# A change to a kernel

A Trainium2 kernel in raw Bass. Each change is traced through the code before it is run; then its result is given, and at the end why.

## The inputs

From the reference program:

~~~python
D_MODEL = 1024
BATCH = 1
SEQ = 512
DEPTH = 2
CTX_LEN = 256
GRID_W = 64
RWKV_HEAD_DIM = 64
RWKV_DIM = D_MODEL
RWKV_HEADS = RWKV_DIM // RWKV_HEAD_DIM
DECAY_LORA = 64
ICLR_LORA = 64
GATE_LORA = 128
CONV_DIM = D_MODEL // 2
CONV_WIDTH = 31
SGU_DIM = D_MODEL // 2
SGU_GROUPS = 8
CHUNK = 128
D_FF = ((8 * D_MODEL // 3 + 255) // 256) * 256
N_BRANCH = 3
NORM_EPS = 1e-6
LN_EPS = 1e-5
GN_EPS = 64e-5
OFF_R = 0
OFF_K = OFF_R + RWKV_DIM
OFF_V = OFF_K + RWKV_DIM
OFF_WF = OFF_V + RWKV_DIM
OFF_WB = OFF_WF + DECAY_LORA
OFF_AF = OFF_WB + DECAY_LORA
OFF_AB = OFF_AF + ICLR_LORA
OFF_G = OFF_AB + ICLR_LORA
RWKV_COLS = OFF_G + GATE_LORA
OFF_CONV = RWKV_COLS
OFF_SGU = OFF_CONV + 2 * CONV_DIM
OFF_GATE = OFF_SGU + 2 * SGU_DIM
P_IN = OFF_GATE + N_BRANCH * D_MODEL
kernel_name = "hybrid_rwkv7_conformer_sgu_prefix_dit"
~~~

The reference program's inputs, by name, type and shape:

~~~text
x: float32 [1, 512, 1024]
c: float32 [1, 1024]
ctx: float32 [1, 256, 1024]
c_ctx: float32 [1024]
w_mod: float32 [2, 1024, 6144]
b_mod: float32 [2, 6144]
norm1_g: float32 [2, 1024]
norm2_g: float32 [2, 1024]
w_in: float32 [2, 1024, 8576]
rwkv_shift: float32 [2, 3, 3456]
rwkv_w0: float32 [2, 2, 1024]
rwkv_w_up: float32 [2, 2, 64, 1024]
rwkv_a0: float32 [2, 2, 1024]
rwkv_a_up: float32 [2, 2, 64, 1024]
rwkv_g_up: float32 [2, 128, 1024]
rwkv_k_k: float32 [2, 1024]
rwkv_k_a: float32 [2, 1024]
rwkv_r_k: float32 [2, 1024]
rwkv_gn_g: float32 [2, 1024]
rwkv_gn_b: float32 [2, 1024]
rwkv_out: float32 [2, 1024, 1024]
conv_dw: float32 [2, 31, 512]
conv_dw_b: float32 [2, 512]
conv_ln_g: float32 [2, 512]
conv_ln_b: float32 [2, 512]
conv_out: float32 [2, 512, 1024]
sgu_ln_g: float32 [2, 512]
sgu_ln_b: float32 [2, 512]
sgu_w: float32 [2, 8, 128, 128]
sgu_b: float32 [2, 8, 128]
sgu_out: float32 [2, 512, 1024]
w_merge: float32 [2, 1024, 1024]
ffn_w_in: float32 [2, 1024, 5632]
ffn_w_out: float32 [2, 2816, 1024]
final_norm_g: float32 [1024]
~~~

## The kernel

This version passes the check below. Parts that the changes do not touch are left out, as marked.

~~~python
import itertools
from contextlib import ExitStack
import numpy as np
import concourse.bass as bass
from concourse import mybir
ALU = mybir.AluOpType
ACT = mybir.ActivationFunctionType
F32 = mybir.dt.float32
P = 128
D = 1024
DEPTH = 2
CTX = 256
LAT = 512
T = CTX + LAT
GRID_W = 64
# ... lines 16 to 18 left out
NCH = T // C
CTX_CH = CTX // C
RD = D
CONV = D // 2
SGU = D // 2
CT = CONV // P
TAPS = 31
# ... lines 26 to 40 left out
H = C // 2
# ... lines 42 to 48 left out
for _name, _n in (("b_mod", 48), ("n1g", 8), ("n2g", 8), ("shift", 9), ("dw", CT * TAPS), ("dwb", CT),
                  ("clg", CT), ("clb", CT), ("slg", CT), ("slb", CT), ("fin", 8), ("vec", 18 * KT)):
# ... lines 51 to 53 left out
PP = {n: i for i, n in enumerate(
# ... lines 55 to 58 left out
H0, LW, LA, LG = 0, 8, 9, 10
# ... lines 60 to 64 left out
PB, BKT, UV = 32, 40, 44
XT_, X_, T_ = 48, 49, 50
# ... lines 67 to 78 left out
CU, CY, SU, SV, VTK = 37, 41, 45, 49, 53
G0 = 57
# ... lines 81 to 84 left out
H1, SGW, SGB, MTMP = 21, 25, 27, 53
ACT0 = 37
class Steps:
    def __init__(self, sem, names, turns=1):
        self.sem, self.names, self.turns = sem, list(names), turns
        self.index = {n: i for i, n in enumerate(self.names)}
        assert len(self.index) == len(self.names)
        self.k = 0
    def at(self, name, turn=0):
        return self.sem, turn * len(self.names) + self.index[name] + 1
    def mark(self, name):
        assert self.names[self.k] == name, (self.names[self.k], name)
        self.k = (self.k + 1) % len(self.names)
        return self.sem, 1
    def end(self, turn=0):
        return self.sem, (turn + 1) * len(self.names)
def names_lora():
    return dict(PE=["w", "a", "g", "pad"],
                A=["raw0", "raw1", "raw2", "act0", "act2"],
# ... lines 104 to 106 left out
HALVES = ((CTX, T), (0, CTX))
UP_ORDER = ((0, 0), (1, 1), (1, 0), (0, 1))
NLEV = 4
GRP = 4
NGRP = NCH // GRP
NTURNED = 13
LANDS = dict(mean=(1, 1), bonus=(1, 0), lw=(0, 0, 0, 1), la=(1, 1, 0, 0), kkn=(0, 0), var=(1, 1), gu=(0, 0))
# ... lines 114 to 142 left out
def weave(order, **streams):
    for letter in WEAVE.get(order, ""):
        next(streams[letter], None)
    for stream in streams.values():
        for _ in stream:
# ... lines 148 to 153 left out
        self.sem, self.per = sem, per
    def at(self, g, j=0):
        return self.sem, g * self.per + j + 1
def mod_thirds(l):
    return [1, 2, 3] if l == 0 else [4, 5]
MOD_ITEMS = 2 * KT
NORMS = {("norm1", 0): 0, ("norm2", 0): 1, ("norm1", 1): 2, ("norm2", 1): 3, ("final", 1): 4}
def branch_flow(l):
    mods = [(m, q) for m in mod_thirds(l) for q in range(MOD_ITEMS)]
    out, due = [], []
    def fill(n):
        for _ in range(n):
            if mods:
                m, q = mods.pop(0)
                out.append(f"m{m}.{q}")
                if q == MOD_ITEMS - 1:
                    due.append([2 if m != 3 else 99, m])
    def entry(name, n):
        out.append(name)
        for x in list(due):
            x[0] -= 1
            if x[0] == 0:
                out.append(f"t{x[1]}")
                due.remove(x)
        fill(n)
    for name in ("cb0", "ca0", "cb1", "ca1", "cb2", "su0", "su1", "su2", "su3", "ca2", "cb3", "sv0", "ca3", "sv1", "sv2", "sv3"):
        entry(name, 2)
    entry("smean", 8)
    entry("svar", 8)
    for j in range(CT):
        entry(f"tr{j}", 0)
    for j in range(CT):
        entry(f"sp{j}", 0)
    assert not mods
    return out + [f"t{m}" for _, m in due]
def merge_flow():
    out = ["g00", "p00", "cmean", "g10", "cvar", "g20", "p20", "g01", "p10", "p01", "g11", "g21", "p11", "p21"]
    for q in range(2, KT):
        out += [f"g0{q}", f"p0{q}", f"g1{q}", f"g2{q}", f"p1{q}", f"p2{q}"]
    return out
def flow_chunks(l):
    out = [n for n in branch_flow(l) if n[0] == "m" or n[:2] in ("cb", "ca", "su", "sv") and n != "svar"]
# ... lines 196 to 198 left out
def gates():
    return [n for n in merge_flow() if n[0] == "g"]
def parts_of_merge():
    return [n for n in merge_flow() if n[0] == "p"]
def names_branch(l):
    a = ["cb0", "cb1", "cb2"] + [f"su{j}" for j in range(CT)] + ["cb3"] + [f"sv{j}" for j in range(CT)]
    a += [f"ssq{j}" for j in range(CT)] + ["sln", "sr"] + [f"sn{j}" for j in range(CT)] + [f"tr{j}" for j in range(CT)]
    a += ["g00"] + [f"csq{j}" for j in range(CT)] + ["g10", "cln", "cr"] + [f"cs{j}" for j in range(CT)] + gates()[2:]
# ... lines 207 to 220 stand in the diff
    return dict(PE=[f"{x}{j}" for j in range(FT) for x in "gu"], A=[f"s{j}" for j in range(FT)], V=[f"a{j}" for j in range(FT)])
def conv_taps(l):
    reach = 15 if l % 2 == 0 else (LAT // GRID_W) - 1
    return [0] + [o for n in range(1, reach + 1) for o in (-n, n)]
def build(nc, x_in, c_in, w_stream, ups_in, par_in, const_in, scanmask_in, sgu_w_in, sgu_b_in, out):
    spill = nc.dram_tensor("x_spill", (P, KT * T), F32, kind="Internal").ap()
    ya_spill = nc.dram_tensor("ya_spill", (P, KT * T), F32, kind="Internal").ap()
    ya_v = ya_spill.rearrange("p (j t) -> p j t", t=T)
    with ExitStack() as st:
        def sem(name):
            return st.enter_context(nc.semaphore(name))
        arena = st.enter_context(nc.sbuf_tensor("arena", [P, NSLOT * T], F32))
# ... lines 233 to 236 left out
        mod = st.enter_context(nc.sbuf_tensor("mod", [P, 48 * 2], F32))
        a_mod = st.enter_context(nc.sbuf_tensor("a_mod", [P, 2 * 2 * KT], F32))
        psum = st.enter_context(nc.psum_tensor("psum", [P, 4, 1024], F32))
# ... lines 240 to 265 left out
        sk, sr, sv = (event(f"shifted_{n}", 4) for n in "krv")
        ll, le, kkm, kk = event("decay_sums", 2), event("decay_rest"), event("kk_max", 2), event("kk_ready")
        bb, bq, kd, kq, kkp, rp = (event(n, 2) for n in ("b", "bq", "kd", "kq", "kkp", "rp"))
        bon, bv = event("bonus_terms"), event("bonus_ready", 2)
        pm, xf, xi, xt = event("masked", 6), event("x_first", 2), event("x_start", 2), event("x_turned", 10)
        tk, uk = event("t_masked", 8), event("u_taken", 8)
        yc, ynr, yb, ya = event("y_centred", 2), event("y_scaled"), event("y_added"), event("y_gated", 2)
        zst, wst, gst, rst = (event(f"{n}_stored", NGRP) for n in ("z", "w", "g", "r"))
        us = [event(f"u_stored{d}", NGRP) for d in DIRS]
        ss = [event(f"state_stored{d}", NCH - 1) for d in DIRS]
# ... lines 276 to 281 stand in the diff
            phases[key] = ph
        lora_chunks = ["w", "a", "g", "pad"]
        res1_chunks, res2_chunks = [f"o{j}0" for j in range(KT)], [f"o{j}{n}" for j in range(KT) for n in range(3)]
        phase("mod", dict(PE=[f"m0.{q}" for q in range(MOD_ITEMS)]))
        phase("lora", names_lora(), DEPTH, lora_chunks)
        for l in range(DEPTH):
            phase(f"branch{l}", names_branch(l), 1, flow_chunks(l))
        phase("res1", names_out(1), DEPTH, res1_chunks)
# ... lines 290 to 292 left out
        modx, modt, modr = event("mod_copied"), event("mod_turned"), event("mod_ready", 2)
        sq, nsum, nln, nr = event("square", KT), event("square_sum"), event("norm_log"), event("norm_rsqrt")
        xn, hh = event("normed", KT), event("modulated", KT)
        order = ["mod"]
        for l in range(DEPTH):
            order += [f"lora{l}", f"pairs{l}", f"branch{l}", f"res1{l}", f"ffn{l}", f"res2{l}"]
        count = dict(mod=MOD_ITEMS)
# ... lines 300 to 310 left out
        def pairs_done(eng, l):
            eng.wait_ge(*ya.at(KT * (l + 1) - 1, 1))
            eng.wait_ge(*sv.at(KT * (l + 1) - 1, 3))
        def settle(eng):
            eng.sem_inc(s_settled, 1)
        def slot(n, a=0, b=T):
            return arena[:, n * T + a:n * T + b]
        def by_chunk(ap, c0=0):
# ... lines 319 to 325 left out
        def par_c(name, k=0, n=1):
            return par[:, PAR[name] + k:PAR[name] + k + n]
        def vec(name, p):
            k = PP[name] * KT + p
            return par_c("vec", k)
# ... lines 331 to 394 left out
        def cols(l):
            return 0 if l < DEPTH - 1 else CTX
        AFTER = (("norm1", 1), ("final", 1))
        NORM_FROM = {("norm2", 0): cols(0), ("norm1", 1): 0, ("norm2", 1): cols(1), ("final", 1): cols(1)}
        def branch_tiles(l):
            spare, rest = itertools.cycle((1, 2)), itertools.cycle((0, 1, 2))
            at = {}
            for name in branch_flow(l):
                if name[:2] == "ca":
                    at[name] = 0
                elif name[0] != "m" and not name[1:].isdigit():
                    at[name] = next(spare)
            for name in merge_flow():
                at[name] = 3 if name[0] == "c" else next(rest)
            return at
        def segs(c0):
            return ([(0, 0, CTX)] if c0 == 0 else []) + [(1, CTX, T)]
# ... lines 412 to 414 left out
        def project(eng, tile, lhs, rhs, c0, off, ready=None):
            mm = None
            for n, (a, b) in enumerate(halves(c0, off)):
                for k in range(len(lhs)):
                    if n == 0 and ready is not None:
                        eng.wait_ge(*ready(k))
                    mm = eng.matmul(psum[0:lhs[k].shape[-1], tile, a - off:b - off], lhsT=lhs[k], rhs=rhs[k][:, a:b],
                                    start=(k == 0), stop=(k == len(lhs) - 1), skip_group_check=True)
            return mm
        def chunk_blocks(n, k0=0, nk=8):
            s = n % 4
            return [ring[:, s * BW + k * P:s * BW + (k + 1) * P] for k in range(k0, k0 + nk)]
        def arrived(eng, key, q):
# ... lines 428 to 433 stand in the diff
        sgu_b = arena[:, SGB * T:SGB * T + CT * P]
        block = st.enter_context(nc.Block())
        @block.sync
        def _(sp):
            last = {}
            def pair_loads(l):
                base = chunk_base[f"pairs{l}"]
                used = (zk, zr, zv)
                def chunk(n):
                    if n >= 4:
                        sp.wait_ge(*used[(n - 4) % 3].at(KT * l + (n - 4) // 3, 1))
                    elif n in last:
# ... lines 446 to 464 left out
            def loads(key, names, freed):
                for q, name in enumerate(names):
# ... lines 467 to 470 left out
            first = phases["mod"]["PE"]
# ... lines 472 to 477 left out
            for l in range(DEPTH):
                S = phases["lora"]["PE"]
                loads(f"lora{l}", lora_chunks, lambda name: S.at(name, l))
# ... lines 481 to 486 left out
            for j in range(KT):
                sp.wait_ge(*xn.at(NORMS["final", 1], j))
                sp.dma_start(out[:, j:j + 1, :], arena[:, None, (H0 + j) * T + CTX:(H0 + j) * T + T]).then_inc(s_out, 16)
            sp.wait_ge(s_out, 16 * KT)
        @block.tensor
        def _(pe):
            freed = {}
            def take(tile, reader):
                if freed.get(tile):
                    pe.wait_ge(*freed[tile])
                freed[tile] = reader
            def mod_item(m, q, n, S, name, key):
# ... lines 499 to 506 left out
                mm.then_inc(*S.mark(name))
# ... lines 508 to 523 left out
            def first_phase():
                S = phases["mod"]["PE"]
                pe.wait_ge(*silu.at(0))
                for q in range(MOD_ITEMS):
                    mod_item(0, q, q, S, f"m0.{q}", "mod")
# ... lines 529 to 533 left out
            def lora_phase(l):
                n = NORMS["norm1", l]
                key, S = f"lora{l}", phases["lora"]["PE"]
                for q, name in enumerate(["w", "a", "g"]):
                    take(q, phases["lora"]["A"].at(f"raw{q}", l))
                    arrived(pe, key, q)
                    project(pe, q, chunk_blocks(q), hs, 0, 0, (lambda k: hh.at(n, k)) if q == 0 else None).then_inc(*S.mark(name))
                arrived(pe, key, 3)
                take(3, None)
                pe.matmul(psum[:, 3, 0:2], lhsT=chunk_blocks(3)[0], rhs=hs[0][:, 0:2], start=True,
                          stop=True).then_inc(*S.mark("pad"))
            def pair_phase(l):
                pe.wait_ge(*phases["lora"]["A"].at("raw0", l))
                y0 = cols(l)
# ... lines 548 to 608 left out
                def decay_tile(t, j):
                    yield from up_tile(t, "lw", lw, LW, 0, sw, j)
# ... lines 611 to 670 left out
                def turned(g, k):
# ... lines 672 to 674 left out
                    for n in range(4):
                        if k < 6:
                            src = bk_chunk(k // 3, 4 * (k % 3) + n)
                        elif k < 10:
# ... lines 679 to 732 left out
                def scan(p):
# ... lines 734 to 772 left out
                    def block(name):
# ... lines 774 to 780 left out
                        elif kind == "w":
# ... lines 782 to 813 left out
                    def add_y(c, terms):
# ... lines 815 to 817 left out
                        for h, left, right in terms:
                            mm = mm64(bank(b, head(h), a, a + C), left, right, (b, h) not in opened, True)
                            opened.add((b, h))
# ... lines 821 to 897 left out
            def branch_phase(l):
# ... lines 899 to 902 left out
                S, A, V, G = ph["PE"], ph["A"], ph["V"], ph["G"]
                c0 = cols(l)
                chunk = {name: n for n, name in enumerate(ph["chunks"])}
                ya_ = [slot(YA0 + j) for j in range(KT)]
                cv = [slot(CY + j) for j in range(CT)]
                sg = [slot(SU + j) for j in range(CT)]
                tiles = branch_tiles(l)
                for name in branch_flow(l):
                    kind, j = name[:2], name[-1]
                    if kind[0] == "m":
# ... lines 913 to 915 left out
                        mod_item(m, q, chunk[name], S, name, key)
                        continue
                    if kind[0] == "t" and kind != "tr":
                        mod_turn(int(kind[1]))
                        continue
                    tile = tiles[name]
# ... lines 922 to 925 left out
                    elif name == "smean":
                        take(tile, V.at(f"sc{CT - 1}"))
                        pe.wait_ge(*A.at(f"sv{CT - 1}"))
                        mm = project(pe, tile, [ones] * CT, [slot(SV + i) for i in range(CT)], c0, c0)
                    elif name == "svar":
                        take(tile, A.at("sr"))
                        pe.wait_ge(*A.at(f"ssq{CT - 1}"))
                        mm = project(pe, tile, [ones] * CT, [slot(H1 + i) for i in range(CT)], c0, c0)
                    elif kind == "tr":
                        take(tile, A.at(name))
                        pe.wait_ge(*A.at(f"sn{j}"))
                        for n in range((T - c0) // P):
                            a = c0 + n * P
                            mm = pe.matmul(psum[:, tile, n * P:n * P + P], lhsT=slot(SV + int(j), a, a + P), rhs=ident,
# ... lines 940 to 945 left out
                        for n in range((T - c0) // P):
                            for g in range(2):
                                mm = pe.matmul(psum[g * HD:g * HD + HD, tile, n * P:n * P + P],
                                               lhsT=arena[:, (VTK + int(j)) * T + n * P + g * HD:(VTK + int(j)) * T + n * P + g * HD + HD],
                                               rhs=sgu_w[:, (2 * int(j) + g) * P:(2 * int(j) + g + 1) * P],
                                               start=True, stop=True, skip_group_check=True)
                    mm.then_inc(*S.mark(name))
# ... lines 953 to 959 stand in the diff
                        pe.wait_ge(*A.at(f"csq{CT - 1}"))
                        take(3, A.at("cr"))
                        mm = project(pe, 3, [ones] * CT, [slot(CU + j) for j in range(CT)], c0, c0)
                    else:
                        tile, b, q = tiles[name], int(name[1]), name[2]
                        own = f"p2{q}" if name[:2] == "p1" else name
                        take(tile, A.at(name) if name[0] == "g" else V.at(name))
                        if name == "p00":
                            pe.wait_ge(s_back, 32 * (l + 1))
                        if name == "p10":
                            pe.wait_ge(*A.at(f"cs{CT - 1}"))
                        if name == "p20":
                            pe.wait_ge(*V.at(f"uv{CT - 1}"))
# ... lines 973 to 976 left out
                    mm.then_inc(*S.mark(name))
            def out_phase(which, l, mov, per, ready, norm):
                c0 = cols(l)
                ph = phases[which]
                S, V = ph["PE"], ph["V"]
                for j in range(KT):
                    tile = j % 3
                    take(tile, V.at(f"x{j}", l))
                    for n in range(per):
# ... lines 986 to 992 left out
                        mm.then_inc(*S.mark(f"o{j}{n}"))
# ... lines 994 to 998 left out
            def ffn_phase(l):
                ph = phases["ffn"]
                S, A, V = ph["PE"], ph["A"], ph["V"]
                c0, n = cols(l), NORMS["norm2", l]
                for i in range(2 * FT):
# ... lines 1004 to 1006 left out
                    project(pe, i % 4, chunk_blocks(i), hs, c0, c0, (lambda k: hh.at(n, k)) if i == 0 else None).then_inc(*S.mark(f"{x}{j}"))
            first_phase()
            for l in range(DEPTH):
# ... lines 1010 to 1012 left out
                last_of = [n for n in parts_of_merge() if n[1] != "0"]
                ready1 = lambda k: phases[f"branch{l}"]["G"].at([n for n in last_of if n[2] == str(k)][-1].replace("p", "m"))
# ... lines 1015 to 1018 left out
        def _(act):
# ... lines 1020 to 1026 left out
            def rsqrt(out_, in_, scale, bias, name_ln, name_exp, A):
                act.activation(out_, in_, ACT.Ln, bias=bias, scale=scale).then_inc(*A.mark(name_ln))
                act.wait_ge(*A.at(name_ln))
                act.activation(out_, out_, ACT.Exp, scale=-0.5).then_inc(*A.mark(name_exp))
# ... lines 1031 to 1041 left out
            def modulated(n, which, c0):
                for j in range(KT):
                    act.wait_ge(*xn.at(n, j))
                    for s, a, b in segs(c0):
                        shift = mod[:, 2 * (24 * which + j) + s:2 * (24 * which + j) + s + 1]
                        gain = a_mod[:, 2 * (KT * which + j) + s:2 * (KT * which + j) + s + 1]
                        ins = act.activation(slot(H0 + j, a, b), slot(H0 + j, a, b), ACT.Identity, bias=shift, scale=gain)
                    ins.then_inc(hh.sem, 1)
            def first_phase():
                S = phases["mod"]["PE"]
# ... lines 1052 to 1054 left out
                for q in range(5, MOD_ITEMS, 2):
                    act.wait_ge(*S.at(f"m0.{q - 4}"))
# ... lines 1057 to 1063 left out
                act.wait_ge(*S.at(f"m0.{MOD_ITEMS - 1}"))
# ... lines 1065 to 1067 left out
            def lora_phase(l):
                ph = phases["lora"]
                A, V, PE = ph["A"], ph["V"], ph["PE"]
                act.wait_ge(s_par, 16 * (l + 1))
                act.dma_start(spill, arena[:, X0 * T:(X0 + KT) * T]).then_inc(s_spill, 16)
                for n, name in enumerate(["w", "a", "g"]):
                    act.wait_ge(*PE.at(name, l))
                    act.activation(slot(T0 + n), psum[:, n, 0:T], ACT.Copy).then_inc(*A.mark(f"raw{n}"))
                act.wait_ge(*V.at("s0c", l))
                act.activation(slot(LW), slot(LW), ACT.Tanh).then_inc(*A.mark("act0"))
                act.wait_ge(*V.at("s2c", l))
                act.wait_ge(s_spill, 16 * (l + 1))
                act.activation(slot(LG), slot(LG), ACT.Sigmoid).then_inc(*A.mark("act2"))
            def pair_phase(l):
                act.wait_ge(*phases["lora"]["V"].end(l))
                y0 = cols(l)
                def rest(t):
# ... lines 1085 to 1205 left out
                    if prep:
                        act.wait_ge(*ex.at(g, 2))
                        for d, col in ((0, E - 1), (1, 0)):
                            k = EC + (g % 2) * 2 * NCH + d * NCH
                            ins = act.activation(arena[:, k:k + NCH, None], ext(d)[:, :, col:col + 1], ACT.Copy)
                        ins.then_inc(ec.sem, 1)
# ... lines 1212 to 1214 left out
                def side_work(p):
                    g = KT * l + p
                    for k in range(NTURNED):
                        act.wait_ge(*tr.at(g, k))
                        b = 6 + k % 2
                        if k < 6:
                            d, c = k // 3, 4 * (k % 3)
                            ins = act.activation(arena[:, BKT * T + (d * NCH + c) * P:BKT * T + (d * NCH + c + 4) * P], bank(b), ACT.Copy)
                        elif k < 10:
                            w = 4 * (k - 6)
                            n = min(4, NCH - w)
                            if n:
                                ins = act.activation(arena[side(1), UV * T + w * P:UV * T + (w + n) * P], bank(b, side(1)), ACT.Copy)
                            lo, hi = max(w, 1), min(w + 4, NCH + 1)
                            at = UV * T + (NCH + lo - 1) * P
                            ins = act.activation(arena[side(0), at:at + (hi - lo) * P], bank(b, side(0), (lo - w) * P, (hi - w) * P), ACT.Copy)
                        else:
                            c = GRP * (k - 10)
                            ins = act.activation(wk(c, b=GRP * P), bank(b), ACT.Copy)
                        ins.then_inc(bk.sem, 1)
                        yield
                    for i in range(NGRP):
                        act.wait_ge(*zg.at(g, i))
                        b = 6 + (NTURNED + i) % 2
                        for d in DIRS:
                            ins = act.activation(tok(UV, d, i * GRP, side(d), b=GRP * P), bank(b, side(d)), ACT.Copy)
                        ins.then_inc(zst.sem, 1)
                        yield
                def scan(p):
# ... lines 1244 to 1262 left out
                    for q in (0, 1):
                        ins = act.activation(quarter(q), arena[lanes(q), XT_ * T:XT_ * T + T].rearrange("p (n k) -> p n k", k=H), ACT.Copy)
                        if q:
                            ins.then_inc(xd.sem, 1)
# ... lines 1267 to 1300 left out
            def branch_phase(l):
                pairs_done(act, l)
                ph = phases[f"branch{l}"]
                A, V, PE = ph["A"], ph["V"], ph["PE"]
                c0 = cols(l)
                n = T - c0
                tiles = branch_tiles(l)
# ... lines 1308 to 1312 left out
                def gate(name):
                    k = gates().index(name)
                    act.wait_ge(*PE.at(name))
                    if k >= 3:
                        act.wait_ge(*V.at(gates()[k - 3].replace("g", "p")))
                    act.activation(slot(G0 + k % 3, c0), psum[:, tiles[name], 0:n], ACT.Sigmoid).then_inc(*A.mark(name))
                def sigmoid(j):
# ... lines 1320 to 1322 left out
                    act.activation(slot(G0 + j % 2, c0), psum[:, tiles[f"cb{j}"], 0:n], ACT.Sigmoid).then_inc(*A.mark(f"cb{j}"))
                def gelu(name, dst):
                    for j in range(CT):
                        act.wait_ge(*PE.at(f"{name}{j}"))
                        act.activation(slot(dst + j, c0), psum[:, tiles[f"{name}{j}"], 0:n], ACT.Gelu_apprx_tanh).then_inc(*A.mark(f"{name}{j}"))
# ... lines 1328 to 1337 left out
                for j in range(CT):
                    act.wait_ge(*V.at(f"sc{j}"))
                    act.activation(slot(H1 + j, c0), slot(SV + j, c0), ACT.Square).then_inc(*A.mark(f"ssq{j}"))
                act.wait_ge(*PE.at("svar"))
                rsqrt(slot(G0 + 2, c0), psum[:, tiles["svar"], 0:n], 1.0 / CONV, eps_c(1), "sln", "sr", A)
                for j in range(CT):
                    act.wait_ge(*V.at(f"sm{j}"))
                    act.activation(slot(SV + j, c0), slot(SV + j, c0), ACT.Identity, bias=par_c("slb", j), scale=par_c("slg", j)).then_inc(*A.mark(f"sn{j}"))
                for j in range(CT):
                    act.wait_ge(*PE.at(f"tr{j}"))
                    act.activation(slot(VTK + j, 0, n), psum[:, tiles[f"tr{j}"], 0:n], ACT.Copy).then_inc(*A.mark(f"tr{j}"))
                if l == 0:
                    copied(3)
                act.wait_ge(*V.at(f"u{CT - 1}"))
                gate("g00")
                for j in range(CT):
                    act.wait_ge(*V.at(f"cc{j}"))
                    act.activation(slot(CU + j, c0), slot(CY + j, c0), ACT.Square).then_inc(*A.mark(f"csq{j}"))
# ... lines 1356 to 1358 left out
                for j in range(CT):
                    act.wait_ge(*V.at(f"cn{j}"))
                    act.activation(slot(CY + j, c0), slot(CY + j, c0), ACT.Silu, bias=par_c("clb", j), scale=par_c("clg", j)).then_inc(*A.mark(f"cs{j}"))
# ... lines 1362 to 1371 left out
            def ffn_phase(l):
                ph = phases["ffn"]
                A, V, PE = ph["A"], ph["V"], ph["PE"]
                c0 = cols(l)
                for j in range(FT):
# ... lines 1377 to 1379 left out
                    act.activation(slot(YA0 + j % 2, c0), psum[:, 2 * j % 4, 0:T - c0], ACT.Silu).then_inc(*A.mark(f"s{j}"))
            first_phase()
            for l in range(DEPTH):
# ... lines 1383 to 1386 left out
                act.wait_ge(*modr.at(mod_thirds(l)[1], 1))
# ... lines 1388 to 1393 left out
        def _(dve):
            def mod_ready(m):
                third = m % MOD_TURNS
                if m == MOD_TURNS:
                    b, gain = const[:, C_EARLY:C_EARLY + 2 * KT], const[:, C_EARLY + 2 * KT:C_EARLY + 3 * KT]
                else:
                    dve.wait_ge(s_par, 16 * (m // MOD_TURNS + 1))
                    b = par[:, PAR["b_mod"] + 2 * KT * third:PAR["b_mod"] + 2 * KT * (third + 1)]
                    gain = par[:, PAR["n2g"]:PAR["n2g"] + KT] if third else par[:, PAR["n1g"]:PAR["n1g"] + KT]
                dve.wait_ge(*modt.at(m))
                dve.tensor_tensor(mod[:, 4 * KT * third:4 * KT * (third + 1)].rearrange("p (j s) -> p j s", s=2),
                                  bank(MOD_BANK[m], a=0, z=32).rearrange("p (j s) -> p j s", s=2),
                                  b[:, :, None].to_broadcast([P, 2 * KT, 2]), ALU.add).then_inc(modr.sem, 2 if third == 1 else 1)
                if third != 1:
                    dve.wait_ge(*modr.at(m, 0))
                    which, o = (0, 2 * KT) if third == 0 else (1, 2 * 4 * KT)
                    dve.scalar_tensor_tensor(
                        out=a_mod[:, 2 * KT * which:2 * KT * (which + 1)].rearrange("p (j s) -> p j s", s=2),
                        in0=mod[:, o:o + 2 * KT].rearrange("p (j s) -> p j s", s=2), scalar=1.0,
                        in1=gain[:, :, None].to_broadcast([P, KT, 2]), op0=ALU.add, op1=ALU.mult).then_inc(modr.sem, 1)
            def normed(n, c0):
                dve.wait_ge(*nr.at(n))
                for j in range(KT):
                    dve.tensor_tensor(slot(H0 + j, c0), slot(X0 + j, c0), slot(NT, c0), ALU.mult).then_inc(xn.sem, 1)
            def shift(V, l, raw, dst, w0, w1, w2, n0, n1, n2):
                dve.tensor_scalar(slot(dst), slot(raw), w1, None, ALU.mult).then_inc(*V.mark(n0))
                dve.wait_ge(*V.at(n0, l))
                for a, b in ((0, CTX), (CTX, T)):
                    ins = dve.scalar_tensor_tensor(out=slot(dst, a + 1, b), in0=slot(raw, a, b - 1), scalar=w0,
                                                   in1=slot(dst, a + 1, b), op0=ALU.mult, op1=ALU.add)
                ins.then_inc(*V.mark(n1))
                dve.wait_ge(*V.at(n1, l))
                for a, b in ((0, CTX), (CTX, T)):
                    ins = dve.scalar_tensor_tensor(out=slot(dst, a, b - 1), in0=slot(raw, a + 1, b), scalar=w2,
                                                   in1=slot(dst, a, b - 1), op0=ALU.mult, op1=ALU.add)
                ins.then_inc(*V.mark(n2))
            def lora_phase(l):
                ph = phases["lora"]
                A, V = ph["A"], ph["V"]
# ... lines 1433 to 1437 left out
            def pair_phase(l):
                dve.wait_ge(*phases["lora"]["A"].end(l))
                y0 = cols(l)
                def mul(ev, out, a, b):
                    dve.tensor_tensor(out, a, b, ALU.mult).then_inc(ev.sem, 1)
                dve.memset(ext(0)[:, :, 0:1], 1.0).then_inc(edge.sem, 1)
                dve.tensor_scalar(arena[:, OMK:OMK + KT], par_c("vec", PP["ka"] * KT, KT), -1.0, 1.0, ALU.mult, ALU.add).then_inc(omk.sem, 1)
# ... lines 1445 to 1447 left out
                def shifted(x, g, p, raw, done, rawslot, dst, j, whole):
# ... lines 1449 to 1453 left out
                    dve.scalar_tensor_tensor(out=slot(dst, a + 1, b), in0=slot(rawslot, a, b - 1), scalar=vec(f"{x}0", p),
                                             in1=slot(dst, a + 1, b), op0=ALU.mult, op1=ALU.add).then_inc(done.sem, 1)
                    yield
                    dve.wait_ge(*done.at(g, 2 * j))
                    dve.scalar_tensor_tensor(out=slot(dst, a, b - 1), in0=slot(rawslot, a + 1, b), scalar=vec(f"{x}2", p),
                                             in1=slot(dst, a, b - 1), op0=ALU.mult, op1=ALU.add).then_inc(done.sem, last)
                    yield
                def rest(t):
# ... lines 1462 to 1466 left out
                    def r_shift(j):
                        if prep:
                            yield from shifted("r", g, t, raw_r, sr, kr(g, 0, 1), R_, j, False)
# ... lines 1470 to 1501 left out
                    def r_scaled(d):
                        dve.wait_ge(*sr.at(g, 3))
# ... lines 1504 to 1507 left out
                    if prep:
                        for d in DIRS:
                            dve.wait_ge(*sw.at(g, 3))
                            dve.tensor_tensor_scan(slot(SW + d), slot(SCANMASK), slot(SW + d), 0.0, ALU.mult, ALU.add).then_inc(ll.sem, 1)
# ... lines 1512 to 1520 left out
                    if prep:
                        dve.wait_ge(*kke.at(g))
                        dve.scalar_tensor_tensor(out=slot(KK_), in0=slot(K_), scalar=vec("kk", t), in1=slot(kr(g, 1, 1)),
                                                 op0=ALU.mult, op1=ALU.mult).then_inc(kk.sem, 1)
# ... lines 1525 to 1537 left out
                def tail(t):
# ... lines 1539 to 1543 left out
                    def centred(j):
                        if tail and (j == 0 or l < DEPTH - 1):
                            a, b = HALVES[j]
                            dve.wait_ge(*mean.at(g - 2, j))
                            dve.scalar_tensor_tensor(out=slot(PT0, a, b), in0=landed("mean", j, j), scalar=-1.0 / HD, in1=slot(PT0, a, b),
                                                     op0=ALU.mult, op1=ALU.add).then_inc(yc.sem, 1 if l < DEPTH - 1 else 2)
                            yield
                    def bonus_times_v(j):
                        if pair and (j == 0 or l < DEPTH - 1):
# ... lines 1553 to 1556 left out
                            dve.tensor_tensor(slot(BN + (g - 1) % 2, a, b), slot(V_, a, b), landed("bonus", j, j),
                                              ALU.mult).then_inc(bv.sem, 1 if l < DEPTH - 1 else 2)
                            yield
                    def gated(j):
                        if tail and (j == 0 or l < DEPTH - 1):
# ... lines 1562 to 1566 left out
                            dve.tensor_tensor(slot(GZ, a, b), slot(PT0, a, b), landed("gu", j, j),
                                              ALU.mult).then_inc(ya.sem, 1 if l < DEPTH - 1 else 2)
# ... lines 1569 to 1571 left out
                    yield from centred(0)
                    yield from centred(1)
                    yield from bonus_times_v(0)
                    yield from bonus_times_v(1)
                    if tail:
                        dve.wait_ge(*yrs.at(g - 2))
                        dve.scalar_tensor_tensor(out=slot(PT0, y0), in0=slot(PT0, y0), scalar=vec("gng", t - 2), in1=slot(PT1, y0),
                                                 op0=ALU.mult, op1=ALU.mult).then_inc(ynr.sem, 1)
# ... lines 1580 to 1582 left out
                        dve.scalar_tensor_tensor(out=slot(PT0, y0), in0=slot(PT0, y0), scalar=vec("gnb", t - 2), in1=slot(BN + g % 2, y0),
                                                 op0=ALU.add, op1=ALU.add).then_inc(yb.sem, 1)
                        yield
                    if prep:
                        dve.wait_ge(*sk.at(g, 3))
                        dve.wait_ge(*sr.at(g, 3))
                        if tail:
                            dve.wait_ge(*yb.at(g - 2))
                        dve.scalar_tensor_tensor(out=slot(BN + g % 2, y0), in0=slot(R_, y0), scalar=vec("rk", t), in1=slot(K_, y0),
                                                 op0=ALU.mult, op1=ALU.mult).then_inc(bon.sem, 1)
# ... lines 1593 to 1595 left out
                def scan(p):
                    g = KT * l + p
                    for j in range(6):
# ... lines 1599 to 1604 left out
                        dve.tensor_tensor(dst[:, :, :, 0:n], src[:, :, :, 0:n],
                                          const[:, None, None, k:k + n].to_broadcast([P, 2, 4, n]), ALU.mult).then_inc(pm.sem, 1)
# ... lines 1607 to 1611 left out
                    for h in range(2):
                        mine = by_half(half(XT_, h))
                        dve.wait_ge(*xg.at(g, 5 + 2 * h))
                        dve.tensor_tensor(mine, mine, mask_h("first"), ALU.mult).then_inc(xf.sem, 1)
                        yield
                        dve.wait_ge(*xf.at(g, h))
                        dve.tensor_tensor(mine, mine, const_b(C_ID_H, H), ALU.add).then_inc(xi.sem, 1)
# ... lines 1619 to 1622 left out
                    for n in range(1, NLEV + 1):
                        for h in range(2):
                            dve.wait_ge(*tm.at(g, 2 * (n - 1) + h))
                            dve.tensor_tensor(by_half(half(T_, h)), by_half(bank(2 + h, z=NCH * H)), mask_h(f"lv{n}"), ALU.mult).then_inc(tk.sem, 1)
# ... lines 1627 to 1639 left out
                    for q in (2, 3):
                        ins = dve.tensor_copy(quarter(q), arena[lanes(q), XT_ * T:XT_ * T + T].rearrange("p (n k) -> p n k", k=H))
                        if q == 3:
                            ins.then_inc(xdv.sem, 1)
                        yield
                    dve.wait_ge(*um.at(g, 2 * NLEV + 1))
                    dve.tensor_scalar(pblock(1, lanes(3))[:, :, :, 0:H],
                                      banks(4, lanes(3), 0, NCH * H).rearrange("p h (c n) -> p h c n", n=H), -1.0, None, ALU.mult).then_inc(x5v.sem, 1)
                    yield
                    def u_stored(i):
                        dve.wait_ge(*blk.at(g, BLOCKS.index(f"u{i}")))
                        dve.tensor_scalar(tok(UV, 1, i * GRP, side(1), b=GRP * P), bank(U_BANK, side(1)), -1.0, None, ALU.mult).then_inc(us[1].sem, 1)
                        yield
                    def g_stored(i):
# ... lines 1654 to 1656 left out
                        dve.tensor_tensor(out, src, const[:, None, None, C_ID64:C_ID64 + C].to_broadcast([P, 2, GRP, C]), ALU.add).then_inc(gst.sem, 1)
                        yield
                    def r_stored(i):
                        if i or y0 == 0:
                            dve.wait_ge(*blk.at(g, BLOCKS.index(f"g{i}")))
                            out = both(g, 1, i)
                            dve.tensor_tensor(out, out, banks(4, slice(0, P), 0, 256), ALU.add).then_inc(rst.sem, 2 if i == 1 and y0 else 1)
                            yield
                    def state_stored(n):
# ... lines 1666 to 1668 left out
                        dve.tensor_scalar(state(1, n + 1), state_sum(1, n), chunk_decay(g, 1, seq(1)[n]), None, ALU.mult).then_inc(ss[1].sem, 1)
# ... lines 1670 to 1682 left out
                        weave(("V", l, t), s=scan(t - 1), t=tail(t), p=rest(t))
                    else:
                        weave(("V", l, t), p=rest(t), t=tail(t))
            def branch_phase(l):
                pairs_done(dve, l)
                ph = phases[f"branch{l}"]
                A, V, PE, G = ph["A"], ph["V"], ph["PE"], ph["G"]
                c0 = cols(l)
# ... lines 1691 to 1714 stand in the diff
                        dve.scalar_tensor_tensor(out=slot(dst + j, c0), in0=psum[:, tile, 0:n], scalar=-1.0 / CONV,
                                                 in1=slot(dst + j, c0), op0=ALU.mult, op1=ALU.add).then_inc(*V.mark(f"{name[0]}c{j}"))
                def scaled(name, ready, dst, r):
                    dve.wait_ge(*A.at(ready))
                    for j in range(CT):
                        dve.tensor_tensor(slot(dst + j, c0), slot(dst + j, c0), slot(r, c0), ALU.mult).then_inc(*V.mark(f"{name}{j}"))
                def part(name):
# ... lines 1722 to 1724 left out
                    dve.wait_ge(*A.at(f"g{b}{q}"))
                    if b and q:
                        dve.wait_ge(*G.at(f"m{b}{q - 1}"))
                    dst = slot(MTMP + b - 1, c0) if b else slot(M0 + q, c0)
                    dve.tensor_tensor(dst, psum[:, tiles[name], 0:n], slot(G0 + k % 3, c0), ALU.mult).then_inc(*V.mark(name))
                for j in range(CT):
                    dve.wait_ge(*A.at(f"cb{j}"))
# ... lines 1732 to 1751 stand in the diff
                        dve.wait_ge(s_sgu, 32 * (l + 1))
                    dve.tensor_tensor(slot(H1 + j, 0, n).rearrange("p (c t) -> p c t", t=P),
                                      psum[:, tiles[f"sp{j}"], 0:n].rearrange("p (c t) -> p c t", t=P),
                                      sgu_b[:, None, j * P:(j + 1) * P].to_broadcast([P, n // P, P]), ALU.add).then_inc(*V.mark(f"sp{j}"))
                    dve.wait_ge(*V.at(f"sp{j}"))
                    dve.tensor_tensor(slot(SU + j, c0), slot(SU + j, c0), slot(H1 + j, 0, n), ALU.mult).then_inc(*V.mark(f"uv{j}"))
# ... lines 1758 to 1763 stand in the diff
                    part(name)
            def out_phase(which, l, gate):
                c0 = cols(l)
                V, PE = phases[which]["V"], phases[which]["PE"]
                last = PE.names[-1][2:]
                for j in range(KT):
                    dve.wait_ge(*PE.at(f"o{j}{last}", l))
                    for s, a, b in segs(c0):
                        x = slot(X0 + j, a, b)
                        k = 2 * (gate * KT + j) + s
                        ins = dve.scalar_tensor_tensor(out=x, in0=psum[:, j % 3, a - c0:b - c0], scalar=mod[:, k:k + 1],
                                                       in1=x, op0=ALU.mult, op1=ALU.add)
                    ins.then_inc(*V.mark(f"x{j}"))
            def ffn_phase(l):
                ph = phases["ffn"]
                A, V, PE = ph["A"], ph["V"], ph["PE"]
                c0 = cols(l)
                for j in range(FT):
                    dve.wait_ge(*PE.at(f"u{j}", l))
                    dve.wait_ge(*A.at(f"s{j}", l))
                    dve.tensor_tensor(slot(ACT0 + j, c0), psum[:, (2 * j + 1) % 4, 0:T - c0], slot(YA0 + j % 2, c0), ALU.mult).then_inc(*V.mark(f"a{j}"))
# ... lines 1785 to 1787 left out
            mod_ready(0)
            for l in range(DEPTH):
# ... lines 1790 to 1793 left out
                dve.wait_ge(*modr.at(mod_thirds(l)[1], 1))
                out_phase("res1", l, 2)
                normed(NORMS["norm2", l], cols(l))
# ... lines 1797 to 1801 left out
            for j in range(KT):
                dve.scalar_tensor_tensor(out=slot(H0 + j, CTX), in0=slot(X0 + j, CTX), scalar=par_c("fin", j), in1=slot(NT, CTX),
                                         op0=ALU.mult, op1=ALU.mult).then_inc(xn.sem, 1)
        @block.gpsimd
        def _(pool):
            def pair_phase(l):
                y0 = cols(l)
                for p in range(KT):
                    g = KT * l + p
                    pool.wait_ge(*ya.at(g, 1))
                    pool.dma_start(ya_v[:, p:p + 1, y0:T], arena[:, None, GZ * T + y0:GZ * T + T]).then_inc(s_ya, 16)
            def merge_phase(l):
# ... lines 1814 to 1819 stand in the diff
                    if not b:
                        continue
                    m, mine = slot(M0 + q, c0), name.replace("p", "m")
                    pool.wait_ge(*V.at(name))
                    if q in before:
                        pool.wait_ge(*G.at(before[q]))
                    before[q] = mine
                    settle(pool)
                    pool.tensor_tensor(m, m, slot(MTMP + b - 1, c0), ALU.add).then_inc(*G.mark(mine))
# ... lines 1829 to 1838 left out
def weight_stream(x):
# ... lines 1840 to 1851 left out
    for l in range(DEPTH):
# ... lines 1853 to 1860 left out
        at = dict(cb=OFF_CONV + CONV, ca=OFF_CONV, su=OFF_SGU, sv=OFF_SGU + SGU, g0=OFF_GATE, g1=OFF_GATE + D, g2=OFF_GATE + 2 * D)
        for name in flow_chunks(l):
# ... lines 1863 to 1865 left out
            elif name[:2] in at:
                put(tile(w_in, at[name[:2]] + j * P))
            elif name[:2] == "p0":
# ... lines 1869 to 1881 left out
def up_blocks(x):
    out = np.zeros((DEPTH, KT, P, NUP), np.float32)
    for l in range(DEPTH):
        for p in range(KT):
            s = slice(p * P, p * P + P)
            for n, name in enumerate(("rwkv_w_up", "rwkv_a_up")):
# ... lines 1888 to 1890 left out
def parameters(x, l):
    cols = [tiled(x["b_mod"][l]), tiled(x["norm1_g"][l]), tiled(x["norm2_g"][l])]
    cols.append(np.stack([x["rwkv_shift"][l][t, off:off + P] for off in (OFF_W, OFF_A, OFF_G) for t in range(3)], 1))
    cols.append(x["conv_dw"][l].reshape(TAPS, CT, P).transpose(2, 1, 0).reshape(P, CT * TAPS))
    cols += [tiled(x[n][l]) for n in ("conv_dw_b", "conv_ln_g", "conv_ln_b", "sgu_ln_g", "sgu_ln_b")]
    cols.append(tiled(x["final_norm_g"]))
# ... lines 1897 to 1899 left out
    cols += [tiled(v) for v in vec]
    return np.concatenate(cols, 1)
def constants(x):
# ... lines 1903 to 1911 left out
    for d in DIRS:
        after = (b > a) if d == 0 else (b < a)
        for name in MASKS + MASKS_H:
            if name == "strict":
                m = 1.0 * after
            elif name == "incl":
                m = 1.0 * (after | (a == b))
            elif name == "first":
                m = -1.0 * (after & (a // 2 == b // 2))
            else:
                w = 2 ** int(name[2:])
                same = a // (2 * w) == b // (2 * w)
                up, lo = a % (2 * w) >= w, b % (2 * w) < w
                m = 1.0 * (same & ((up & lo) if d == 0 else (~up & ~lo)))
# ... lines 1926 to 1937 left out
def kernel(**inputs):
# ... lines 1939 to 1943 left out
    arrays = {
# ... lines 1945 to 1952 left out
        "sgu_b": np.repeat(x["sgu_b"].reshape(DEPTH, CT, 2, P), HD, axis=2).transpose(0, 2, 1, 3).reshape(DEPTH, P, CT * P),
# ... lines 1954 to 1962 left out
~~~

## The check

Each version is built for the chip and then run in the instruction-level simulator with its race detector on. The run must end, and the outputs must be finite and agree with the reference within bounds. A version can fail by a data race, a semaphore race, a deadlock, NaN or inf, wrong values, a read of memory that it has not written, or a refusal by the build. The simulator fills memory that was never written with NaN and refuses most reads of bytes that still belong to an earlier tile.

## Change 1, to the kernel above

~~~diff
--- before.py
+++ after.py
@@ -207,14 +207,16 @@
     v = []
     for j in range(CT):
         v += [f"u{j}"]
+        if j == CT - 1:
+            v += SC + SM
+            continue
         for n in range(len(conv_taps(l))):
             v += [f"y{j}_{n}"] + [x for x in SIDE[l].get((j, n), []) if x[:3] != "mod"]
     v += [f"{x}{j}" for j in range(CT) for x in ("sp", "uv")]
     v += ["p00"] + [f"cc{j}" for j in range(CT)] + [f"cn{j}" for j in range(CT)] + parts_of_merge()[1:]
-    return dict(PE=[n for n in branch_flow(l) if n[0] != "t" or n[1] == "r"] + merge_flow(), A=a, V=v, G=[n.replace("p", "m") for n in parts_of_merge() if n[1] != "0"])
+    return dict(PE=[n for n in branch_flow(l) if n[0] != "t" or n[1] == "r"] + merge_flow(), A=a, V=v, G=[f"y{CT - 1}_{n}" for n in range(len(conv_taps(l)))] + [n.replace("p", "m") for n in parts_of_merge() if n[1] != "0"])
 SC, SM = [f"sc{j}" for j in range(CT)], [f"sm{j}" for j in range(CT)]
-SIDE = [{(1, 30): ["mod1"], (3, 16): SC, (3, 20): ["mod2"], (3, 27): SM},
-        {(2, 14): ["mod4"], (3, 14): SC + ["mod5"] + SM}]
+SIDE = [{(1, 30): ["mod1"]}, {(2, 14): ["mod4"]}]
 def names_out(per):
     return dict(PE=[f"o{j}{n}" for j in range(KT) for n in range(per)], V=[f"x{j}" for j in range(KT)])
 def names_ffn():
@@ -276,6 +278,7 @@
         edge, omk = event("edge_ready"), event("omk_ready")
         ups = [sem(f"ups_in_{i}") for i in range(3)]
         phases = {}
+        s_weighted = sem("tap_weighted")
         def phase(key, names, turns=1, chunks=()):
             ph = {e: Steps(sem(f"{key}_{e}"), ns, turns) for e, ns in names.items() if ns}
             ph["chunks"] = list(chunks)
@@ -428,6 +431,36 @@
             eng.wait_ge(w_in[q % 4], 16 * (chunk_base[key] // 4 + q // 4 + 1))
         def load_chunk(eng, n):
             eng.dma_start(ring[:, None, (n % 4) * BW:(n % 4 + 1) * BW], w_v[:, n:n + 1, :]).then_inc(w_in[n % 4], 16)
+        def weighted_count(l, m):
+            return m + (len(conv_taps(0)) - 1) * l
+        def conv_tap(eng, S, l, j, m):
+            c0 = cols(l)
+            o = conv_taps(l)[m]
+            y, u = slot(CY + j), slot(CU + j)
+            if m == 0:
+                eng.tensor_scalar(y[:, c0:T], u[:, c0:T], par_c("dw", j * TAPS + 15), par_c("dwb", j), ALU.mult, ALU.add).then_inc(*S.mark(f"y{j}_0"))
+                return
+            eng.wait_ge(*S.at(f"y{j}_{m - 1}"))
+            w = par_c("dw", j * TAPS + 15 + o)
+            lo, hi = max(0, -o), max(0, o)
+            if eng is nc.gpsimd:
+                weighted = slot(MTMP)
+                eng.tensor_scalar(weighted[:, c0:T], u[:, c0:T], w, None, ALU.mult).then_inc(s_weighted, 1)
+                eng.wait_ge(s_weighted, weighted_count(l, m))
+                u = weighted
+            def add(out, in0):
+                if eng is nc.gpsimd:
+                    return eng.tensor_tensor(out, out, in0, ALU.add)
+                return eng.scalar_tensor_tensor(out=out, in0=in0, scalar=w, in1=out, op0=ALU.mult, op1=ALU.add)
+            if c0 == 0:
+                add(y[:, lo:CTX - hi], u[:, lo + o:CTX - hi + o])
+            if l % 2 == 0:
+                gy, gu_ = (x[:, CTX:T].rearrange("p (r w) -> p r w", w=GRID_W) for x in (y, u))
+                ins = add(gy[:, :, lo:GRID_W - hi], gu_[:, :, lo + o:GRID_W - hi + o])
+            else:
+                a, b, s = CTX + lo * GRID_W, T - hi * GRID_W, o * GRID_W
+                ins = add(y[:, a:b], u[:, a + s:b + s])
+            ins.then_inc(*S.mark(f"y{j}_{m}"))
         hs = [slot(H0 + j) for j in range(KT)]
         cond = arena[:, COND:COND + KT * 32].rearrange("p (k m) -> p k m", m=32)
         sgu_w = arena[:, SGW * T:SGW * T + GROUPS * P]
@@ -953,7 +986,7 @@
                 for name in merge_flow():
                     if name == "cmean":
                         pe.wait_ge(*modr.at(mod_thirds(l)[-1], 1))
-                        pe.wait_ge(*V.at(f"y{CT - 1}_{len(conv_taps(l)) - 1}"))
+                        pe.wait_ge(*G.at(f"y{CT - 1}_{len(conv_taps(l)) - 1}"))
                         mm = project(pe, 3, [ones] * CT, cv, c0, c0)
                     elif name == "cvar":
                         pe.wait_ge(*V.at(f"cc{CT - 1}"))
@@ -1691,24 +1724,6 @@
                 n = T - c0
                 taps = conv_taps(l)
                 tiles = branch_tiles(l)
-                def grid(k, t, horizontal=True):
-                    return slot(k, CTX).rearrange("p (r w) -> p r w", w=GRID_W)
-                def tap(j, o, m):
-                    w = par_c("dw", j * TAPS + 15 + o)
-                    lo, hi = max(0, -o), max(0, o)
-                    ins = None
-                    if c0 == 0:
-                        ins = dve.scalar_tensor_tensor(out=slot(CY + j, lo, CTX - hi), in0=slot(CU + j, lo + o, CTX - hi + o),
-                                                       scalar=w, in1=slot(CY + j, lo, CTX - hi), op0=ALU.mult, op1=ALU.add)
-                    if l % 2 == 0:
-                        y, u = grid(CY + j, 0), grid(CU + j, 0)
-                        ins = dve.scalar_tensor_tensor(out=y[:, :, lo:GRID_W - hi], in0=u[:, :, lo + o:GRID_W - hi + o],
-                                                       scalar=w, in1=y[:, :, lo:GRID_W - hi], op0=ALU.mult, op1=ALU.add)
-                    else:
-                        a, b, s = CTX + lo * GRID_W, T - hi * GRID_W, o * GRID_W
-                        ins = dve.scalar_tensor_tensor(out=slot(CY + j, a, b), in0=slot(CU + j, a + s, b + s),
-                                                       scalar=w, in1=slot(CY + j, a, b), op0=ALU.mult, op1=ALU.add)
-                    return ins
                 def centred(name, tile, dst):
                     dve.wait_ge(*PE.at(name))
                     for j in range(CT):
@@ -1732,20 +1747,15 @@
                     dve.wait_ge(*PE.at(f"ca{j}"))
                     dve.tensor_tensor(slot(CU + j, c0), psum[:, 0, 0:n], slot(G0 + j % 2, c0), ALU.mult).then_inc(*V.mark(f"u{j}"))
                     dve.wait_ge(*V.at(f"u{j}"))
-                    for m, o in enumerate(taps):
-                        if m == 0:
-                            dve.tensor_scalar(slot(CY + j, c0), slot(CU + j, c0), par_c("dw", j * TAPS + 15), par_c("dwb", j),
-                                              ALU.mult, ALU.add).then_inc(*V.mark(f"y{j}_0"))
-                        else:
-                            dve.wait_ge(*V.at(f"y{j}_{m - 1}"))
-                            tap(j, o, m).then_inc(*V.mark(f"y{j}_{m}"))
-                        for name in SIDE[l].get((j, m), []):
-                            if name == "sc0":
-                                centred("smean", tiles["smean"], SV)
-                            elif name == "sm0":
-                                scaled("sm", "sr", SV, G0 + 2)
-                            elif name[:3] == "mod":
-                                mod_ready(int(name[3]))
+                    if j == CT - 1:
+                        centred("smean", tiles["smean"], SV)
+                        mod_ready(mod_thirds(l)[1])
+                        scaled("sm", "sr", SV, G0 + 2)
+                        continue
+                    for m in range(len(taps)):
+                        conv_tap(dve, V, l, j, m)
+                        if (j, m) in SIDE[l]:
+                            mod_ready(mod_thirds(l)[0])
                 for j in range(CT):
                     dve.wait_ge(*PE.at(f"sp{j}"))
                     if j == 0:
@@ -1758,6 +1768,7 @@
                 if l == 0:
                     mod_ready(3)
                 part("p00")
+                dve.wait_ge(*G.at(f"y{CT - 1}_{len(taps) - 1}"))
                 centred("cmean", 3, CY)
                 scaled("cn", "cr", CY, NT)
                 for name in parts_of_merge()[1:]:
@@ -1814,6 +1825,9 @@
                 ph = phases[f"branch{l}"]
                 V, G = ph["V"], ph["G"]
                 c0 = cols(l)
+                pool.wait_ge(*V.at(f"u{CT - 1}"))
+                for m in range(len(conv_taps(l))):
+                    conv_tap(pool, G, l, CT - 1, m)
                 before = {}
                 for name in parts_of_merge():
                     b, q = int(name[1]), int(name[2])
~~~

### Trace

1. Hunks in order.
 - `names_branch`: for j=3, V's y-marks are replaced by `SC + SM`. G gains `y3_0`… before the `m` names, and `SIDE` keeps only mod1 and mod4.
 - `build`: new semaphore `s_weighted`.
 - Helpers: `weighted_count` and `conv_tap(eng, S, l, j, m)`, touching slots `CY + j`, `CU + j` and, on Pool, `MTMP`.
 - PE: `cmean` waits on G's last `y3` mark instead of V's.
 - DVE: the local `tap` and `grid` go. For j=3 the DVE runs centred, `mod_ready`, scaled, then `continue`.
 - DVE: a wait on G's last `y3` mark after `part("p00")`.
 - Pool: waits for V `u3`, then runs every tap of j=3 before the merge work.

2. Mark order. For j=3 V's names read u3, sc0..sc3, sm0..sm3, sp0. The DVE code marks `u3`, then `{name[0]}c{j}` in `centred`, then `sm{j}` in `scaled`, and `mod_ready` marks nothing in V. For j<3 the `y` marks come from `conv_tap(dve, V, …)`. G's list starts with 31 names at l=0 and 15 at l=1 (reach 512/64−1 = 7), and Pool marks them first. The assertions in `Steps.mark` hold.

3. Could `mod_ready` before `scaled` close a cycle? At l=0 it is mod 2. `branch_flow` emits 16 entries with two mod items each, so item m2.15 lands after `sv3`. The counter of 2 falls at `smean` and `svar`, placing `t2` after `svar` and before `tr0`. `svar` needs `A.at("ssq3")`, which needs sc3, and V issues that before `mod_ready(2)`. PE therefore reaches t2 without needing any sm. At l=1 mod 5 also finishes after `sv3`, which gives the same position. No cycle.

4. Could the merge deadlock? V waits for G `y3_30` after `p00`. Pool reaches that mark needing only V `u3` and its own marks. PE's `p00` needs `s_back`, whose producer is not printed, but neither it nor its wait is altered. PE's `cmean` waits on the same Pool mark. Every edge runs forward.

5. The counter `s_weighted`. Tap m at l=0 waits for m: 1 at m=1, 15 at m=15, 30 at m=30. At l=1 it waits for m + 30: 31 up to 44. Pool alone increments it, once per tap with m≥1, so the count is met exactly by the tap's own multiply. Reuse of the weighted slot by tap m+1 comes after `eng.wait_ge(*S.at(f"y{j}_{m - 1}"))`, where m now stands for m+1, so the preceding add has signalled. No semaphore race.

6. Operand legality and the Pool's other operands. The multiply takes SBUF slots and a `[P,1]` parameter, and the add takes SBUF only, so no Pool operand is in PSUM. `u` for j=3 is slot 40, written by the DVE and covered by `pool.wait_ge(*V.at("u3"))`. `y` is slot 44, first written by `y3_0`. At l=0 each tap issues two adds, over [0,256) and [256,768), but only the last increments. The next tap reads both regions. The Trainium skill says GPSIMD cores run in order, each on its own 16 partitions, and these operands stay in their own partitions. This point is weaker than the next and is not needed.

7. Who else uses `weighted = slot(MTMP)` while the taps run? The printed constants are `CU, CY, SU, SV, VTK = 37, 41, 45, 49, 53` and `H1, SGW, SGB, MTMP = 21, 25, 27, 53`. MTMP is therefore slot 53, and VTK + 0 is also slot 53, in the same arena.
 - Earlier, MTMP was written only by `part` for b≥1: `dst = slot(MTMP + b - 1, c0)`. On the DVE queue this follows the four `sp` steps, each behind `dve.wait_ge(*PE.at(f"sp{j}"))`, so the VTK readers were finished.
 - Now Pool writes it from the moment `u3` is complete, through tap 30 at l=0.

8. Users of VTK + 0. ACT runs `act.activation(slot(VTK + j, 0, n), psum[:, tiles[f"tr{j}"], 0:n], ACT.Copy)` for j=0, writing slot 53, columns 0 to 768 at l=0. PE then reads `lhsT=arena[:, (VTK + int(j)) * T + …]` in sp0. Pool writes `weighted[:, c0:T]`, columns 0 to 768, so the bytes coincide fully.

9. Is anything ordering the two? ACT's tr0 waits for PE `tr0`, which waits for A `sn0`, which waits for V `sm0`, which the DVE runs after `u3`. That chain puts tr0 after u3 only. Pool's loop waits for V `u3`, its own G marks and `s_weighted`. Nothing in Pool's taps waits on A `tr0` or PE `sp0`, and ACT's tr0 waits on no G mark. The DVE's wait for G `y3_30` stands after the sp and uv steps, too late to cover tr0 or sp0. Both sides are open: Pool's writes and its add's read of slot 53 against ACT's write, and Pool's writes against PE's read.

10. Do they meet in time? Pool must do 30 multiplies and 60 adds at l=0. The skill puts a two-input GPSIMD operation at 4497 ns for 2048 elements, so the chain over 768 columns takes on the order of 100 µs or more. The path from u3 to tr0 on the other engines is a few statistics steps, 4 sc, 4 ssq, mod_ready, 4 sm and sn0, which is shorter. The overlap is expected in the middle of the taps. At l=1 columns 256 to 768 of Pool meet columns 0 to 512 of VTK, still overlapping at 256 to 512.

11. Remaining check: `sr` writes G0 + 2 and `sm` reads it before the third gate, as before, and the csq steps follow `cc`, which follows the Pool wait. Those close.

12. Forecast: the ordering, counters and names close, but the Pool's scratch slot 53 is also VTK slot 0, with no wait between Pool's taps and ACT's tr0 or PE's sp0. The race detector should report unordered accesses in layer 0. The damaged values of the gating product would show only afterwards.

Verdict before the run: it fails with a data race (chance of passing: 4 in 100).

### Result

The version failed with a data race.

~~~text
RaceCondition: Single-core race (core 0)
WRITE(arena) without proper synchronization with prior op READ(arena) which is Pool instruction #16, but this WRITE is only synchronized with Pool instructions through #4.
Prior Instruction I-38419 :  PL TensorTensor wait:S[tap_weighted]>=1 out=[dt.float32@arena_set+33793:[[47616, 128], [1, 255]]] in=[dt.float32@arena_set+33793:[[47616, 128], [1, 255]], dt.float32@arena_set+40704:[[47616, 128], [1, 255]]] op=AluOpType.add 
Current Instruction I-32243 : ACT Activation wait:S[branch0_PE]>=67 out=[dt.float32@arena_set+40704:[[47616, 128], [1, 768]]] in=[dt.float32@psum_set+1024:[[4096, 128], [1, 768]], 0, 1, 0] func=ActivationFunctionType.Copy  update:S[branch0_A]++1
~~~

## Trying a fix

Step 9 found it. Offset 40704 is 53 × 768, `slot(MTMP)` and `slot(VTK)`; 33793 is slot 44. ACT's tr0 copy overwrites what Pool #16, a tap add, reads. Slot 58, `G0 + 1`, lies idle from `u3` until `g10`, which follows the taps.

~~~diff
--- before.py
+++ after.py
@@ -445,5 +445,5 @@
             lo, hi = max(0, -o), max(0, o)
             if eng is nc.gpsimd:
-                weighted = slot(MTMP)
+                weighted = slot(G0 + 1)
                 eng.tensor_scalar(weighted[:, c0:T], u[:, c0:T], w, None, ALU.mult).then_inc(s_weighted, 1)
                 eng.wait_ge(s_weighted, weighted_count(l, m))
~~~

The last earlier reader of slot 58 is `u3`, which Pool awaits. Its next writer, `g10`, follows the `csq` steps in ACT's queue; those wait for `cc`, which follows the DVE's wait for G's last tap. Counts stay unchanged. `g00` uses slot 57 and `sr` slot 59. The risk is a left-out user of slot 58, perhaps in `copied`, or a second hidden fault around slots 40 and 44. Chance of passing: 85 in 100.

The patched version passed the check.

The run confirms that with the scratch in slot 58 nothing the check looks for remains; the patched version was not run on a chip. The patch cures the fault: it moves the bytes, adds no wait, and gives up neither overlap nor any part of the change. That slot 58 lies idle holds for the printed names; for left-out users it was an assumption, which the pass supports.

## Why change 1 failed

The rule comes from the Trainium skill: engines are independent and are ordered only by semaphores. Before the change `MTMP` was written only by `part`, on the DVE's queue behind the waits for PE's `sp` steps, so the VTK slots had been read by then. Pool has no such wait before its taps.

The failing version was not run on a chip, where its result would likely be wrong: ACT can replace the products before Pool adds them, or Pool can overwrite VTK before PE's `sp0`.

The trace in hindsight. The forecast before the first run was right, and by the real cause. Steps 7 to 9 decided it, and they hold. The message shows one of the pairs in step 9; the other pairs, with PE's `sp0` included, are not shown by it.

Step 6 is false in "At l=0 each tap issues two adds": tap 0 issues one `tensor_scalar` and no add, which leaves 30 taps and 60 adds, as step 10 counts.

Step 10 rested on a guess for the other engines' path, and its time estimate was not needed: missing order decides. Step 4 rested on the unprinted producer of `s_back`. The pass of the patched version closes the doubts on counts and waits in the simulator.

To carry over. When work moves to another engine and takes a scratch slot, resolve the slot's number against every other name with that number. Then look for an order, made by waits together with queue order, between the new writes and reads and each other user whose access conflicts with them, since one engine's queue order that protected the old use does not carry over.
